# A change to a kernel

A Trainium2 kernel in raw Bass. Each change is traced through the code before it is run; then its result is given, and at the end why.

## The inputs

From the reference program:

~~~python
D_MODEL = 1024
BATCH = 1
SEQ = 1024
DEPTH = 1
HEAD_DIM = 64
NSA_HEADS = D_MODEL // (2 * HEAD_DIM)
FOX_HEADS = D_MODEL // (2 * HEAD_DIM)
NSA_KV_HEADS = max(1, NSA_HEADS // 4)
NSA_HPG = NSA_HEADS // NSA_KV_HEADS
NSA_WIDTH = NSA_HEADS * HEAD_DIM
FOX_WIDTH = FOX_HEADS * HEAD_DIM
MIX_WIDTH = NSA_WIDTH + FOX_WIDTH
KV_WIDTH = NSA_KV_HEADS * HEAD_DIM
CMP_BLOCK = 32
CMP_STRIDE = 16
CMP_HIDDEN = 2 * HEAD_DIM
SEL_BLOCK = 64
N_SELECT = 16
WINDOW = 512
NSA_Q_BLOCK = 64
FOX_Q_BLOCK = 128
ROPE_THETA = 500000.0
ROPE_DIM = HEAD_DIM // 4
N_GROUPS = 4
EXPERTS_PER_GROUP = 4
N_EXPERTS = N_GROUPS * EXPERTS_PER_GROUP
TOP_K_IN_GROUP = 2
D_EXPERT = D_MODEL // 2
PLE_DIM = 256
EPS = 1e-6
NEG_INF = -1e30
FORCE_BONUS = 1e4
IN_SPLITS = (NSA_WIDTH, KV_WIDTH, KV_WIDTH, KV_WIDTH, KV_WIDTH, KV_WIDTH, KV_WIDTH,
             3 * NSA_HEADS, FOX_WIDTH, FOX_WIDTH, FOX_WIDTH, FOX_HEADS)
IN_COLS = sum(IN_SPLITS)
kernel_name = 'hymba_nsa_fox_hmoe_layer'
~~~

The reference program's inputs, by name, type and shape:

~~~text
x: float32 [1, 1024, 1024]
p: float32 [1, 1, 1024, 256]
positions: int32 [1, 1024]
g_mix: float32 [1, 1024]
w_in: float32 [1, 1024, 2848]
b_nsa_gate: float32 [1, 24]
b_forget: float32 [1, 8]
pe_cmp_k: float32 [1, 32, 64]
w_cmp_k1: float32 [1, 2048, 128]
w_cmp_k2: float32 [1, 128, 64]
pe_cmp_v: float32 [1, 32, 64]
w_cmp_v1: float32 [1, 2048, 128]
w_cmp_v2: float32 [1, 128, 64]
beta_nsa: float32 [1, 512]
beta_fox: float32 [1, 512]
w_out: float32 [1, 1024, 1024]
g_ffn: float32 [1, 1024]
w_group: float32 [1, 1024, 4]
b_group: float32 [1, 4]
w_router: float32 [1, 1024, 16]
b_router: float32 [1, 16]
w_gate_e: float32 [1, 16, 1024, 512]
w_up_e: float32 [1, 16, 1024, 512]
w_down_e: float32 [1, 16, 512, 1024]
g_ple: float32 [1, 1024]
w_ple_gate: float32 [1, 1024, 1024]
b_ple_gate: float32 [1, 1024]
w_ple_proj: float32 [1, 256, 1024]
g_final: float32 [1024]
~~~

## The kernel

This version passes the check below. Parts that the changes do not touch are left out, as marked.

~~~python
import itertools
from contextlib import ExitStack
import numpy as np
import concourse.bass as bass
from concourse import mybir
F32 = mybir.dt.float32
F32R = mybir.dt.float32r
BF16 = mybir.dt.bfloat16
I32 = mybir.dt.int32
U32 = mybir.dt.uint32
ALU = mybir.AluOpType
ACT = mybir.ActivationFunctionType
X = mybir.AxisListType.X
P = 128
D = 1024
S = 1024
KD = D // P
NT = S // P
HD = 64
NH = 8
# ... lines 21 to 52 left out
R_MIN, R_CUM = HD, HD + 3
def constants():
# ... lines 55 to 83 left out
    for b in range(3):
        c[R_MIN + b, K_ROW + b] = -1.0
# ... lines 86 to 123 left out
def stage_project(nc, a, K, T):
# ... lines 125 to 127 left out
    with Scope(nc, "prj") as sc:
# ... lines 129 to 214 left out
        def stores_before(n):
            return sum(1 for m in range(n % 2, n, 2) if FIXED[m][1] is not None)
        def rope_nth(n):
            return sum(1 for m in range(n) if FIXED[m][2])
# ... lines 219 to 221 left out
        with sc.block() as block:
            @block.sync
            def _(sp):
# ... lines 225 to 257 left out
                for n, cols in enumerate(VCH):
# ... lines 259 to 265 left out
                    if n == 1:
# ... lines 267 to 270 left out
                        for half in range(2):
                            sp.dma_start(k_raw0[half * HD:(half + 1) * HD, :], T["feat"][6, 0:HD, :]).then_inc(T["k_in0"], 16)
                        for half in range(2):
                            sp.dma_start(q_raw0[half * HD:(half + 1) * HD, :], T["feat"][0, 0:HD, :]).then_inc(T["q_in0"], 16)
                    if n == 0:
                        sp.wait_ge(k_roped, 1)
                        for g in range(GROUPS):
                            for half in range(2):
                                sp.dma_start(kc_dup[half * HD:(half + 1) * HD, g, :],
# ... lines 280 to 325 left out
            def _(act):
# ... lines 327 to 405 left out
                for n in range(3):
# ... lines 407 to 411 left out
                    w = sum(x[1] for x in VCH[n])
# ... lines 413 to 429 left out
            def _(dve):
# ... lines 431 to 561 left out
                def v_split(n, part):
                    w = sum(x[1] for x in VCH[n])
# ... lines 564 to 601 left out
                for n in range(3):
                    w = sum(x[1] for x in VCH[n])
# ... lines 604 to 615 left out
            def _(pe):
# ... lines 617 to 703 left out
                for n in range(3):
# ... lines 705 to 709 left out
                    w = sum(x[1] for x in VCH[n])
# ... lines 711 to 722 left out
CAUSAL, NEAR, BLOCKS, FOX = "causal", "near", "blocks", "fox"
LEFT = ([(0, 0, 4)], [(1, 1, 4), (3, 3, 4)], [(2, 2, 4)])
BANKS = {
    CAUSAL: (LEFT, ([(0, 4, 8)], [(1, 4, 8)], [(2, 4, 8)], [(3, 4, 8)], [(4, 4, 8)], [(5, 5, 8), (7, 7, 8)], [(6, 6, 8)])),
    NEAR: (LEFT, ([(3, 4, 8)], [(4, 4, 8)], [(2, 4, 7), (0, 4, 5)], [(5, 5, 8), (7, 7, 8)], [(1, 4, 6), (6, 6, 8)])),
# ... lines 728 to 730 left out
MINIMA = {
    CAUSAL: ([(0, 0, 1, 0), (2, 0, 3, 0)], [(1, 0, 2, 0), (5, 4, 6, 3)], [(3, 0, 4, 0)], [(4, 0, 4, 0)], [(5, 0, 4, 0)],
             [(6, 0, 4, 0)], [(7, 0, 4, 0)], [(4, 4, 5, 3), (6, 4, 7, 3)], [(7, 4, 8, 3)]),
    NEAR: ([(0, 0, 1, 1), (2, 0, 3, 1)], [(1, 0, 2, 1)], [(3, 0, 4, 1)], [(4, 0, 4, 1)], [(5, 1, 5, 1)], [(6, 2, 6, 1)],
           [(7, 3, 7, 1)], [(4, 4, 5, 4), (5, 5, 6, 4), (6, 6, 7, 4), (7, 7, 8, 4)]),
    BLOCKS: ([(q, 0, 1, 2) for q in range(4)], [(q, 0, 1, 2) for q in range(4, 8)]),
}
MINIMA[FOX] = MINIMA[CAUSAL]
M_FAR, M_DIAG, M_CMP = 0, 4, 5
def mask_of(branch, kb, q):
    if branch == BLOCKS:
        return M_CMP + q
    return M_DIAG if q == kb else M_FAR if branch == NEAR and q == kb + WB else None
def stage_attention(nc, a, K, T):
    with Scope(nc, "att") as sc:
        HEADS = 2 * NH
        QS, RAW, ST, MX, PT, TM = 3, 2, 2, 4, 3, 2
        held = [K[n][:, s].rearrange("p k n -> p (k n)") for n in ("w_raw", "w_hi", "w_lo") for s in range(2)]
        k_raw, q_raw = ([first, sc.sb(f"{n}1", [P, S])] for n, first in (("k_raw", held[0]), ("q_raw", held[1])))
        q_one = [held[3], *(sc.sb(f"q_one{s}", [P, S], F32R) for s in range(1, QS))]
        q_two = [sc.sb(f"q_two{s}", [P, S], F32R) for s in range(QS)]
        k_one, k_two, w_one = ([first, sc.sb(f"{n}1", [P, S], F32R)]
                               for n, first in (("k_one", held[5]), ("k_two", held[2]), ("w_one", held[4])))
        w_two = [sc.sb(f"w_two{g}", [P, S], F32R) for g in range(GROUPS)]
        x_one, x_two = (sc.sb(n, [P, S], F32R) for n in ("x_one", "x_two"))
        fox_keys = [(k_one[0], k_two[0], w_one[0]), (x_one, x_two, w_two[0]), (k_one[1], k_two[1], w_one[1])]
        prob = sc.sb("prob", [P, PT, 512])
        mx = [sc.sb(f"mx{s}", [P, NT * 5]) for s in range(2)]
        mT = [sc.sb(f"mT{s}", [3 * NT, P], F32R) for s in range(2)]
        wt = sc.sb("wt", [P, 2, 4])
        tmp = sc.sb("tmp", [P, TM, 4, HD])
        ps_s = sc.ps("ps_s", [P, ST, 512])
        ps_m = sc.ps("ps_m", [P, MX, 512])
        ps_o = sc.ps("ps_o", [P, 2, 512])
        q_in, k_in = [T["q_in0"], sc.sem("q_in1")], [T["k_in0"], sc.sem("k_in1")]
        gk_hi, q_hi, q_lo = (T[n] for n in ("gk_hi", "q_hi", "q_lo"))
        two_in = [sc.sem(f"two_in{s}") for s in range(QS)]
        row_in = [sc.sem(f"row_in{s}") for s in range(QS)]
        row_rest = [sc.sem(f"row_rest{s}") for s in range(QS)]
        key_in = [sc.sem(f"key_in{s}") for s in range(QS)]
        (gk_lo, fk_hi, fk_lo, row_set, third_set, scored, expd, weighed, min_scored, min_taken,
         joined, min_turned, min_copied, o_part, o_made, added, own_dve) = (
            sc.sem(n) for n in ("gk_lo", "fk_hi", "fk_lo", "row_set", "third_set", "scored",
                                "expd", "weighed", "min_scored", "min_taken", "joined", "min_turned", "min_copied",
                                "o_part", "o_made", "added", "own_dve"))
        c = K["c"]
        def branches(i):
            return (CAUSAL, NEAR, BLOCKS) if i < NH else (FOX,)
        units = [(i, br, half) for i in range(HEADS) for br in branches(i) for half in range(2)]
        banks = [(u, n) for u, (i, br, half) in enumerate(units) for n in range(len(BANKS[br][half]))]
        NB = len(banks)
        def pieces(b):
            u, n = banks[b]
            out, at = [], 0
            for kb, qa, qb in BANKS[units[u][1]][units[u][2]][n]:
                out.append((kb, qa, qb, at))
                at += (qb - qa) * P
            return out, at
        def head_of(b):
            return units[banks[b][0]][0]
        bank_end = [sum(1 for b in range(NB) if head_of(b) <= i) for i in range(HEADS)]
        unit_end = [sum(1 for b in range(NB) if banks[b][0] <= u) for u in range(len(units))]
        minima = [[(br, n) for br in branches(i) for n in range(len(MINIMA[br]))] for i in range(HEADS)]
        min_end = [sum(len(m) for m in minima[:i + 1]) for i in range(HEADS)]
        min_first = [e - len(m) for e, m in zip(min_end, minima)]
        now_at, turn_at = [[] for _ in range(NB)], [None] * NB
        for i in range(HEADS - 1):
            first = bank_end[i - 1] if i else 0
            lo, hi = max(0, first - 2), first + (13 if i < NH else 4)
            ahead = 0 if i else MX - 1
            n = len(minima[i + 1]) - ahead
            for x in range(lo, hi):
                now_at[x] += [(i + 1, ahead + m)
                              for m in range(-(-n * (x - lo) // (hi - lo)), -(-n * (x + 1 - lo) // (hi - lo)))]
            turn_at[hi + 1] = i + 1
        def ring_before(kind, i, m):
            order = [("min", k, x) for k in range(HEADS) for x in [*range(len(minima[k])), "rows"]]
            at = order.index((kind, i, m))
            if at < MX:
                return None
            _, k, x = order[at - MX]
            if x == "rows":
                return min_copied, k + 1
            return min_taken, min_first[k] + x + 1
        def place(i, m):
            before = sum(len(minima[k]) + 1 for k in range(i))
# ... lines 817 to 826 stand in the diff
            @block.sync
            def _(sp):
                def load_q(i):
                    h = i % NH
                    row = h // 2 if i < NH else 8 + h // 2
                    for half in range(2):
                        sp.dma_start(q_raw[i % RAW][half * HD:(half + 1) * HD, :],
                                     feat_half(row, h % 2)).then_inc(q_in[i % RAW], 16)
                def load_k(n, row, part):
                    for half in range(2):
                        sp.dma_start(k_raw[n % RAW][half * HD:(half + 1) * HD, :],
                                     feat_half(row, part)).then_inc(k_in[n % RAW], 16)
                def load_raw(i):
                    if i >= RAW:
                        sp.wait_ge(q_lo, i - RAW + 1)
                    load_q(i)
                    if i >= NH:
                        f = i - NH
                        if f >= RAW:
                            sp.wait_ge(fk_lo, f - RAW + 1)
                        else:
                            sp.wait_ge(gk_lo, 3 + f)
                        load_k(i, 12 + f // 2, f % 2)
                def second(i):
                    s = i % QS
                    sp.wait_ge(q_hi, i + 1)
                    sp.dma_start(q_two[s][0:HD, :].bitcast(F32), q_one[s][0:HD, :].bitcast(F32)).then_inc(two_in[s], 16)
                    if i >= NH:
                        f = i - NH
                        one, two, three = fox_keys[f % QS]
                        sp.wait_ge(fk_hi, f + 1)
                        sp.dma_start(three[0:HD, :].bitcast(F32), one[0:HD, :].bitcast(F32)).then_inc(key_in[f % QS], 16)
                        sp.wait_ge(third_set, min(f, QS - 1) + 1)
                        for t in (two, three):
                            sp.dma_start(t[R_CUM:R_CUM + 2, :].bitcast(F32), T["cum"][f]).then_inc(key_in[f % QS], 16)
                def rows(i):
                    sp.wait_ge(min_copied, i + 1)
# ... lines 864 to 870 stand in the diff
                load_q(1)
                second(0)
                for n in range(2):
                    sp.wait_ge(gk_lo, n + 1)
                    load_k(n, 6 + n, 1)
                second(1)
                load_raw(2)
                rows(0)
                w_d = a["w_out"].rearrange("l (k p) n -> (l k) p n", p=P)
                for i in range(HEADS):
                    if i == NH:
                        half = NH * HD
# ... lines 883 to 888 stand in the diff
                    if i + 3 < HEADS:
                        load_raw(i + 3)
                    if i + 2 < HEADS:
                        second(i + 2)
                    if i + 1 < HEADS:
                        rows(i + 1)
            @block.gpsimd
            def _(pool):
                def q_rest(i):
                    pool.wait_ge(q_hi, i + 1)
                    q = q_one[i % QS][HD:P, :]
                    nc.gpsimd.tensor_tensor(q, q_raw[i % RAW][HD:P, :], q.bitcast(F32), ALU.subtract).then_inc(q_lo, 1)
# ... lines 901 to 914 stand in the diff
                    nc.gpsimd.tensor_copy(out[HD:P, :], c[HD:P, K_ROW + col:K_ROW + col + 1].to_broadcast((P - HD, S))
                                          ).then_inc(row_set, 1)
                pattern(0, k_two[0], 0)
                pattern(1, q_two[0], 3)
                pattern(2, w_two[0], 1)
                pattern(3, q_two[1], 3)
                pool.wait_ge(q_lo, 1)
                pool.wait_ge(row_set, 4)
                q_rest(1)
                pattern(4, k_two[1], 0)
                pattern(5, q_two[2], 3)
                pattern(6, w_two[1], 1)
                pattern(7, x_two, 0)
                for n, (hi, lo) in enumerate(((k_one[1], k_two[1]), (w_one[1], w_two[1]))):
                    pool.wait_ge(gk_hi, 3 + n)
                    pool.wait_ge(gk_lo, 2 + n)
                    pool.wait_ge(row_set, 8)
                    nc.gpsimd.tensor_tensor(lo[0:HD, :], k_raw[n][0:HD, :], hi[0:HD, :].bitcast(F32),
                                            ALU.subtract).then_inc(gk_lo, 1)
                def add(u, n):
                    i, br, half = units[u]
                    o = K["o"][:, 4 * half:4 * half + 4, i * HD:(i + 1) * HD]
                    pool.wait_ge(o_part, n + 1)
                    if br == BLOCKS:
                        pool.wait_ge(added, n - 1)
                    nc.gpsimd.tensor_tensor(o, o, tmp[:, n % TM], ALU.add).then_inc(added, 1)
                    pool.wait_ge(added, n + 1)
                def rows_rest(i):
                    pool.wait_ge(min_copied, i + 1)
# ... lines 944 to 960 stand in the diff
                            n += 1
                            if br == NEAR and half == 0:
                                rows_rest(i + 1)
            @block.tensor
            def _(pe):
                ident = c[:, K_ID:K_ID + P]
                def operands(i, br):
                    g, s = i // (NH // GROUPS), i % QS
                    if br == CAUSAL:
                        return k_one[g], k_two[g], lambda kb: K["vsw"][:, kb, g, :]
                    if br == NEAR:
                        return w_one[g], w_two[g], lambda kb: K["vsw"][:, kb, GROUPS + g, :]
                    if br == BLOCKS:
                        return K["kc_hi"][:, g, :], K["kc_lo"][:, g, :], lambda kb: K["vc"][:, g, :]
                    f = i - NH
                    return fox_keys[f % QS][0], fox_keys[f % QS][1], lambda kb: K["vb"][:, kb, f, :]
                def ready_for_minima(i):
                    pe.wait_ge(q_lo, i + 1)
                    if i == 0:
                        pe.wait_ge(gk_hi, 1)
                    if i == NH // GROUPS:
                        pe.wait_ge(gk_hi, 4)
                    if i >= NH:
                        f = i - NH
                        pe.wait_ge(two_in[i % QS], 16 * (i // QS + 1))
                        pe.wait_ge(key_in[f % QS], 48 * (f // QS + 1))
                        if f < QS:
                            pe.wait_ge(third_set, f + 1)
                def minimum(i, m):
                    br, n = minima[i][m]
                    if m == 0:
                        ready_for_minima(i)
                    if i == 0 and br == NEAR and n == 0:
                        pe.wait_ge(gk_hi, 2)
                    free = ring_before("min", i, m)
                    if free:
                        pe.wait_ge(*free)
                    out, at = ps_m[:, place(i, m), :], 0
                    keys = fox_keys[(i - NH) % QS][2] if br == FOX else operands(i, br)[0]
                    for q, ka, kb, _ in MINIMA[br][n]:
                        lhs = (q_two if br == FOX else q_one)[i % QS][:, q * P:(q + 1) * P]
                        last = nc.tensor.matmul(out[:, at:at + (kb - ka) * P], lhs, keys[:, ka * P:kb * P], start=at == 0,
                                                stop=True, skip_group_check=True)
                        at += (kb - ka) * P
                    last.then_inc(min_scored, 1)
                def turn(i):
                    pe.wait_ge(joined, i + 1)
                    free = ring_before("min", i, "rows")
                    pe.wait_ge(*free)
                    rows = rows_of(i) * NT
                    nc.tensor.transpose(ps_m[0:rows, place(i, "rows"), 0:P],
                                        mx[i % 2][:, 0:rows],
                                        ident).then_inc(min_turned, 1)
                def score(b):
                    i, br, half = units[banks[b][0]]
                    one, two, _ = operands(i, br)
                    first_of_head = b == 0 or head_of(b - 1) != i
                    if i == 0 and br in (CAUSAL, NEAR) and banks[b][1] == 0 and half == 0:
                        pe.wait_ge(gk_lo, 1 if br == CAUSAL else 2)
                        pe.wait_ge(row_set, 4)
                    if i == NH // GROUPS and first_of_head:
                        pe.wait_ge(gk_lo, 4)
                        pe.wait_ge(row_set, 7)
                    if i >= NH and first_of_head:
                        pe.wait_ge(fk_lo, i - NH + 1)
                    if b >= ST:
                        pe.wait_ge(expd, b - ST + 1)
                    out, first, masks = ps_s[:, b % ST, :], True, []
                    parts = pieces(b)[0]
                    for kb, qa, qb, at in parts:
                        nc.tensor.matmul(out[:, at:at + (qb - qa) * P], one[:, kb * P:(kb + 1) * P],
                                         q_one[i % QS][:, qa * P:qb * P], start=first, stop=False, skip_group_check=True)
                        first = False
                        masks += [(at + (q - qa) * P, mask_of(br, kb, q)) for q in range(qa, qb)
                                  if mask_of(br, kb, q) is not None]
                    if first_of_head:
                        pe.wait_ge(two_in[i % QS], 16 * (i // QS + 1))
                        pe.wait_ge(row_in[i % QS], rows_in(i))
                        if i:
                            pe.wait_ge(row_rest[i % QS], rest_in(i))
                    masked = [at for at, _ in masks]
                    for kb, qa, qb, at in parts:
                        own = any(at <= x < at + (qb - qa) * P for x in masked)
                        last = nc.tensor.matmul(out[:, at:at + (qb - qa) * P], two[:, kb * P:(kb + 1) * P],
                                                q_two[i % QS][:, qa * P:qb * P], start=False, stop=not own,
                                                skip_group_check=True)
                    if not masks:
                        last.then_inc(scored, 1)
                    return masks
                def mask_score(b, masks):
                    for at, col in masks:
                        last = nc.tensor.matmul(ps_s[:, b % ST, at:at + P], K["maskb"][:, col * P:(col + 1) * P],
                                                K["identb"][:], start=False, stop=True, skip_group_check=True)
                    if masks:
                        last.then_inc(scored, 1)
                def weigh(b):
                    u = banks[b][0]
                    i, br, half = units[u]
                    value = operands(i, br)[2]
                    first_of_unit = b == 0 or banks[b - 1][0] != u
                    pe.wait_ge(expd, b + 1)
                    if first_of_unit and u >= 2:
                        pe.wait_ge(o_made, u - 1)
                    first, final = first_of_unit, unit_end[u] == b + 1
                    parts = pieces(b)[0]
                    for kb, qa, qb, at in parts:
                        for q in range(qa, qb):
                            end = final and (kb, q) == (parts[-1][0], qb - 1)
                            last = nc.tensor.matmul(ps_o[:, u % 2, (q % 4) * HV:(q % 4 + 1) * HV],
                                                    prob[:, b % PT, at + (q - qa) * P:at + (q - qa + 1) * P], value(kb),
                                                    start=first, stop=end, skip_group_check=True)
                            first = False
                    last.then_inc(weighed, 1)
                for m in range(len(minima[0])):
                    minimum(0, m)
                turn(0)
                for m in range(MX - 1):
                    minimum(1, m)
                mask_score(0, score(0))
                for b in range(NB):
                    left = score(b + 1) if b + 1 < NB else []
                    for k, m in now_at[b]:
                        minimum(k, m)
                    mask_score(b + 1, left)
                    if turn_at[b]:
                        turn(turn_at[b])
                    weigh(b)
            @block.scalar
            def _(act):
                def q_round(i):
                    act.wait_ge(q_in[i % RAW], 32 * (i // RAW + 1))
                    if i >= QS:
                        act.wait_ge(scored, bank_end[i - QS])
                    nc.scalar.activation(q_one[i % QS][:], q_raw[i % RAW][:], ACT.Copy).then_inc(q_hi, 1)
                def group_round(n, out):
                    act.wait_ge(k_in[n % RAW], 32 * (n // RAW + 1))
                    nc.scalar.activation(out[:], k_raw[n % RAW][:], ACT.Copy).then_inc(gk_hi, 1)
                def fox_round(f):
                    act.wait_ge(k_in[f % RAW], 32 * (f // RAW + 3))
                    nc.scalar.activation(fox_keys[f % QS][0][:], k_raw[f % RAW][:], ACT.Copy).then_inc(fk_hi, 1)
                def rows_out(i):
                    act.wait_ge(min_turned, i + 1)
                    if i >= 2:
                        act.wait_ge(row_in[(i - 2) % QS], rows_in(i - 2))
                    if i >= 3:
                        act.wait_ge(row_rest[(i - 2) % QS], rest_in(i - 2))
# ... lines 1107 to 1112 stand in the diff
                    if b >= PT:
                        act.wait_ge(weighed, b - PT + 1)
                    nc.scalar.activation(prob[:, b % PT, 0:w], ps_s[:, b % ST, 0:w], ACT.Exp, scale=-1.0).then_inc(expd, 1)
                group_round(1, w_one[0])
                q_round(1)
                group_round(2, k_one[1])
                group_round(3, w_one[1])
                rows_out(0)
                act.wait_ge(min_copied, 1)
                act.wait_ge(row_set, 2)
                for q in range(NT // 2, NT):
                    act.dma_start(q_two[0][R_MIN:R_MIN + 3, q * P:(q + 1) * P].bitcast(F32),
                                  mT[0][q * 3:(q + 1) * 3, :].bitcast(F32)).then_inc(row_in[0], 16)
                exps(0)
                for b in range(NB):
                    i = head_of(b)
                    j = b - (bank_end[i - 1] if i else 0)
                    if b + 1 < NB:
                        exps(b + 1)
                    if j == 1 and i + 2 < HEADS:
                        q_round(i + 2)
                        if i + 2 >= NH:
                            fox_round(i + 2 - NH)
                    if turn_at[b]:
                        rows_out(turn_at[b])
            @block.vector
            def _(dve):
                own = Tally(own_dve)
                def first_keys(n, one, two):
                    dve.wait_ge(gk_hi, 1 if n == 0 else 2)
                    nc.vector.tensor_tensor(two[0:HD, :], k_raw[n][0:HD, :], one[0:HD, :].bitcast(F32),
                                            ALU.subtract).then_inc(gk_lo, 1)
                def minimum(i, m):
                    br, n = minima[i][m]
                    if m == 0 and i >= 2:
                        dve.wait_ge(min_turned, i - 1)
                    dve.wait_ge(min_scored, min_first[i] + m + 1)
                    at, p, rows = 0, ps_m[:, place(i, m), :], rows_of(i)
                    for q, ka, kb, col in MINIMA[br][n]:
                        w, low = (kb - ka) * P, (q * rows + col if col < 3 else 3 * NT + 2 * q + col - 3)
                        low = mx[i % 2][:, low:low + 1]
                        first, final = mask_of(br, ka, q), mask_of(br, kb - 1, q)
                        if first is None and final is None:
                            last = nc.vector.tensor_reduce(low, p[:, at:at + w], X, ALU.min)
                        else:
                            mask_at = (final + 1) * P - w if final is not None else first * P
                            last = nc.vector.tensor_tensor_reduce(p[:, at:at + w], p[:, at:at + w],
                                                                  K["maskb"][:, mask_at:mask_at + w], 1.0, -2.0 * NEG,
                                                                  ALU.add, ALU.min, low)
                        at += w
                    last.then_inc(min_taken, 1)
                def join(i):
                    dve.wait_ge(min_taken, min_end[i])
                    rows = rows_of(i)
                    cols = min(rows, 2)
                    m = mx[i % 2][:, 0:rows * NT].rearrange("p (q c) -> p q c", c=rows)[:, 4:8, 0:cols]
                    second = mx[i % 2][:, 3 * NT:].rearrange("p (q c) -> p q c", c=2)[:, 4:8, 0:cols]
                    nc.vector.tensor_tensor(m, m, second,
                                            ALU.min).then_inc(joined, 1)
                parts = 0
                def leave(u):
                    nonlocal parts
                    i, br, half = units[u]
                    p = ps_o[:, u % 2, 0:4 * HV].rearrange("p (q d) -> p q d", q=4)
                    w = wt[:, u % 2, :]
                    qs = slice(4 * half, 4 * half + 4)
                    dve.wait_ge(weighed, unit_end[u])
                    own.inc(nc.vector.reciprocal(w, p[:, :, HD]))
                    own.wait(dve)
                    if i < NH:
                        gate = i * 3 + (1 if br == CAUSAL else 2 if br == NEAR else 0)
                        own.inc(nc.vector.tensor_tensor(w, w, K["gate"][:, qs, gate], ALU.mult))
                        own.wait(dve)
                    if br == BLOCKS and half == 0:
                        own.inc(nc.vector.tensor_tensor(w[:, 0:1], w[:, 0:1], c[:, K_VALID:K_VALID + 1], ALU.mult))
                        own.wait(dve)
                    wide = w.unsqueeze(2).to_broadcast((P, 4, HD))
                    if br in (CAUSAL, FOX):
                        nc.vector.tensor_tensor(K["o"][:, qs, i * HD:(i + 1) * HD], p[:, :, 0:HD], wide,
                                                ALU.mult).then_inc(o_made, 1)
# ... lines 1193 to 2276 left out
~~~

## The check

Each version is built for the chip and then run in the instruction-level simulator with its race detector on. The run must end, and the outputs must be finite and agree with the reference within bounds. A version can fail by a data race, a semaphore race, a deadlock, NaN or inf, wrong values, a read of memory that it has not written, or a refusal by the build. The simulator fills memory that was never written with NaN and refuses most reads of bytes that still belong to an earlier tile.

## Change 1, to the kernel above

~~~diff
--- before.py
+++ after.py
@@ -817,10 +817,16 @@
             return (before + (len(minima[i]) if m == "rows" else m)) % MX
         def rows_of(i):
             return 3 if i < NH else 1
+        def sp_rows(i):
+            return NT // 2 if i < NH else 3
+        def act_rows(i):
+            return range(NT // 2, NT) if i == 0 else range(3, 5) if i >= NH else range(0)
+        def pool_rows(i):
+            return range(0) if i == 0 else range(NT // 2, NT) if i < NH else range(5, NT)
         def rows_in(i):
-            return sum(16 * (NT // 2 if k else NT) for k in range(i % QS, i + 1, QS))
+            return sum(16 * (sp_rows(k) + len(act_rows(k))) for k in range(i % QS, i + 1, QS))
         def rest_in(i):
-            return sum(16 * NT // 2 for k in range(i % QS, i + 1, QS) if k)
+            return sum(16 * len(pool_rows(k)) for k in range(i % QS, i + 1, QS))
         def feat_half(row, half):
             return T["feat"][row, half * HD:(half + 1) * HD, :]
         with sc.block() as block:
@@ -864,7 +870,7 @@
                     if i < QS:
                         sp.wait_ge(row_set, 2 * i + 2)
                     rows = rows_of(i)
-                    for q in range(NT // 2):
+                    for q in range(sp_rows(i)):
                         sp.dma_start(q_two[i % QS][R_MIN:R_MIN + rows, q * P:(q + 1) * P].bitcast(F32),
                                      mT[i % 2][q * rows:(q + 1) * rows, :].bitcast(F32)).then_inc(row_in[i % QS], 16)
                 load_k(1, 7, 0)
@@ -883,6 +889,9 @@
                         sp.dma_start(K["cos"][:, 0:half], a["beta_nsa"].to_broadcast((P, half))).then_inc(T["vec_in"], 16)
                         sp.dma_start(K["cos"][:, half:D], a["beta_fox"].to_broadcast((P, half))).then_inc(T["vec_in"], 16)
                         sp.dma_start(K["sin"][:], a["g_ffn"].to_broadcast((P, D))).then_inc(T["vec_in"], 16)
+                    if i > NH:
+                        sp.wait_ge(row_in[i % QS], rows_in(i))
+                        sp.wait_ge(row_rest[i % QS], rest_in(i))
                     if NH < i <= NH + WRING:
                         k = i - NH - 1
                         sp.dma_start(K["w_out"][:, k, :], w_d[k]).then_inc(T["w_out_in"][k], 16)
@@ -901,14 +910,14 @@
                     pool.wait_ge(q_lo, i + 1)
                 def k_rest(f):
                     one, two, three = fox_keys[f % QS]
-                    if f < QS:
-                        pool.wait_ge(scored, bank_end[NH - 1 - QS + f])
-                        nc.gpsimd.memset(three[HD:P, :].bitcast(F32), 0.0).then_inc(third_set, 1)
-                        pool.wait_ge(third_set, f + 1)
                     pool.wait_ge(fk_hi, f + 1)
                     nc.gpsimd.tensor_tensor(two[0:HD, :], k_raw[f % RAW][0:HD, :], one[0:HD, :].bitcast(F32),
                                             ALU.subtract).then_inc(fk_lo, 1)
                     pool.wait_ge(fk_lo, f + 1)
+                def third(f):
+                    pool.wait_ge(scored, bank_end[NH - 1 - QS + f])
+                    nc.gpsimd.memset(fox_keys[f][2][HD:P, :].bitcast(F32), 0.0).then_inc(third_set, 1)
+                    pool.wait_ge(third_set, f + 1)
                 def pattern(n, out, col):
                     if n:
                         pool.wait_ge(row_set, n)
@@ -944,17 +953,19 @@
                     if i < QS:
                         pool.wait_ge(row_set, 2 * i + 2)
                     rows = rows_of(i)
-                    for q in range(NT // 2, NT):
+                    for q in pool_rows(i):
                         pool.dma_start(q_two[i % QS][R_MIN:R_MIN + rows, q * P:(q + 1) * P].bitcast(F32),
                                        mT[i % 2][q * rows:(q + 1) * rows, :].bitcast(F32)).then_inc(row_rest[i % QS], 16)
                 n = 0
                 for i in range(HEADS):
                     if i + 2 < HEADS:
                         q_rest(i + 2)
-                        if i + 2 >= NH:
-                            k_rest(i + 2 - NH)
                     if i >= NH and i + 1 < HEADS:
                         rows_rest(i + 1)
+                    if i + 2 < HEADS and i + 2 >= NH:
+                        k_rest(i + 2 - NH)
+                    if NH - QS <= i < NH:
+                        third(i - (NH - QS))
                     for u, (head, br, half) in enumerate(units):
                         if head == i and br in (NEAR, BLOCKS):
                             add(u, n)
@@ -1107,6 +1118,11 @@
                     rows = rows_of(i) * NT
                     nc.scalar.activation(mT[i % 2][0:rows, :], ps_m[0:rows, place(i, "rows"), 0:P],
                                          ACT.Copy).then_inc(min_copied, 1)
+                    if i >= NH:
+                        act.wait_ge(min_copied, i + 1)
+                        for q in act_rows(i):
+                            act.dma_start(q_two[i % QS][R_MIN:R_MIN + 1, q * P:(q + 1) * P].bitcast(F32),
+                                          mT[i % 2][q:q + 1, :].bitcast(F32)).then_inc(row_in[i % QS], 16)
                 def exps(b):
                     w = pieces(b)[1]
                     act.wait_ge(scored, b + 1)
~~~

### Trace

1. The diff, in order.
- Helpers: `sp_rows`, `act_rows` and `pool_rows` are new. `rows_in` and `rest_in` are rebuilt on them (thresholds of `row_in`, `row_rest`).
- SP `rows(i)`: the loop covers `range(sp_rows(i))`.
- SP main loop: for `i > NH`, two waits are added, on `row_in[i % QS]` and `row_rest[i % QS]`.
- Pool `k_rest`: it loses the memset of `three[HD:P]`, the `scored` wait and the `third_set` wait. A new `third(f)` holds them.
- Pool `rows_rest`: the loop covers `pool_rows(i)`.
- Pool main loop: for `i >= NH`, `rows_rest(i + 1)` now precedes `k_rest`. `third(i - 5)` runs at i = 5, 6, 7.
- ACT `rows_out`: for `i >= NH` it waits on its own copy, then issues two DMAs from `mT` into `q_two`, counted on `row_in`.

2. Do the row shares cover 0..7 exactly once?
- Head 0: SP 0..3, ACT `range(4, 8)` (the existing prologue loop issues these), Pool none.
- Heads 1..7: SP 0..3, Pool 4..7.
- Heads 8..15: SP 0..2, ACT 3..4, Pool 5..7.

Each case adds to eight. The prologue still issues head 0's ACT part, and the new ACT block is limited to `i >= NH`, so nothing is issued twice.

3. Thresholds by hand.
- `rows_in(0)` = 16*(4+4) = 128, as before.
- `rows_in(3)` = 128+64 = 192.
- `rows_in(8)`, slot 2, k = 2, 5, 8: 64+64+16*5 = 208; `rest_in(8)` = 64+64+48 = 176.
- `rows_in(15)`, slot 0, k = 0, 3, 6, 9, 12, 15: 128+64+64+80*3 = 496; `rest_in(15)` = 0+64+64+48*3 = 272.

These equal the DMAs issued at 16 apiece.

4. Could head i+3's increments meet a wait meant for head i on the same slot? SP `rows(i + 3)` waits `min_copied >= i + 4`. That copy is in ACT's `rows_out(i + 3)`, which follows `rows_out(i + 2)`, where ACT waited for `row_in[i % QS] >= rows_in(i)` and `row_rest[i % QS] >= rest_in(i)`. Pool's DMAs wait for the same `min_copied`, and ACT's own come after it. Head i is therefore full before any increment of head i+3, so no semaphore race arises here.

5. The new ACT DMAs read `mT`, written by the preceding ACTIVATE. The added `act.wait_ge(min_copied, i + 1)` waits for its completion. The destination is one fp32-sized row at partition R_MIN = 64, 128 columns, and `mT[i % 2][q:q + 1, :]` has the same shape. ACT may issue DMAs. PE has finished scoring head i-3 before `turn(i)`, whose `min_turned` ACT waited on, so the old readers of that `q_two` slot are done.

6. Can the new SP waits deadlock? At i = 9, SP issued its own part of `rows(9)` in iteration 8. ACT's part follows `turn(9)`. In head 8, `hi = first + 4`, so the turn comes at bank j = 5. Pool's part is `rows_rest(9)` in Pool iteration 8, after `q_rest(10)`, which needs `q_hi` 11; that comes from ACT at j = 1 of head 8, with raw data loaded by SP at iteration 7. Of what SP still owes, `second(11)` feeds `minimum(11, ·)` from the last banks of head 9 on. None of the producers needs it. At i = 15 nothing is left for SP to load after the waits. The cycle does not exist.

7. Does `rows_rest(i + 1)` before `k_rest` block anything? In Pool iteration 8, `rows_rest(9)` waits for the copy after j = 5 of head 8. `k_rest(2)` then supplies `fk_lo` 3, needed by head 10's first score. PE reaches j = 5 of head 8 with `fk_lo` 1 from Pool iteration 6. SP's `load_raw(12)` needs `fk_lo >= 3` at its iteration 9, and Pool provides that without needing head 12. This is closed by the one-head lead.

8. The moved memset. `third(f)` clears `fox_keys[f][2][HD:P]` after `scored >= bank_end[NH - 1 - QS + f]`, i.e. `bank_end[4 + f]`. The targets come from `fox_keys`:
- f = 0, Pool iteration 5: `w_one[0]`. Its NEAR readers are heads 0..3 (g = i // 4). The wait covers heads 0..4. Safe.
- f = 1, iteration 6: `w_two[0]`, readers heads 0..3; the wait covers heads 0..5. Safe.
- f = 2, iteration 7: `w_one[1]`, readers heads 4..7. The wait is `bank_end[6]`, which covers heads 0..6 only.

Is anything else holding f = 2 back until head 7's NEAR scores are done?

9. Pool iteration 7 in order: `q_rest(9)` waits `q_hi >= 10`; `k_rest(1)` waits `fk_hi >= 2`; then `third(2)`. ACT produces both at `j == 1` of head 7 (`q_round(9)`, `fox_round(1)`). Head 7's units run CAUSAL, NEAR, BLOCKS, and CAUSAL alone has 3+7 = 10 banks, so j = 1 is well before NEAR. The `add` calls of head 7, whose `o_part` waits depend on NEAR being weighed, come after `third(2)`. Earlier adds concern heads up to 6.

In the version before, `k_rest(2)` ran at i = 8, after all adds of head 7. That program order covered head 7; the printed `scored` threshold never did. Moving the memset drops it.

10. Does PE really read the cleared bytes? `operands(7, NEAR)` returns `w_one[1], w_two[1]`, and `score` passes `one[:, kb * P:(kb + 1) * P]`, all 128 partitions. So Pool writes `w_one[1][64:128]` while head 7's NEAR matmuls read it, with no wait either way: `third_set` is waited by PE only for FOX heads. Engines run independently and only semaphores order them. If the memset lands first, the low half of the query correction meets zero keys, which is finite but shifts scores.

11. Remaining place: SP `second(10)` at iteration 8 writes `three[0:HD]` after `fk_hi >= 3`, and ACT's `q_round(10)` before it waits `scored >= bank_end[7]`. That half stays ordered; only the memset is exposed.

12. Forecast: row counts, semaphore thresholds and progress hold. `third(2)` has an unordered write against head 7's NEAR reads of `w_one[1]` on every schedule. The race detector should report this before any value comparison; altered values would be the secondary effect.

Verdict before the run: it fails with a data race (chance of passing: 4 in 100).

### Result

The version failed with a data race.

~~~text
RaceCondition: Single-core race (core 0)
READ(att_w_one1) without proper synchronization with prior op WRITE(att_w_one1) which is Pool instruction #118, but this READ is only synchronized with Pool instructions through #113.
Prior Instruction I-2676 :  PL Memset wait:S[att_scored]>=140 out=[dt.float32@att_w_one1_set+65536:[[1024, 64], [1, 1024]]] mode=Const constant=0  update:S[att_third_set]++1
Current Instruction I-4734 :  PE Matmult wait:S[att_expd]>=149 out=[dt.float32@att_ps_s_set:[[1024, 128], [1, 512]]] in=[dt.float32r@att_q_one1_set:[[1024, 128], [1, 512]], dt.float32r@att_w_one1_set:[[1024, 128], [1, 128]]] start_tensor_calc=True stop_tensor_calc=False tile_size=(128, 128) tile_position=(0, 0) 
~~~

## Trying a fix

Steps 8 to 10 found this fault: I-2676 is the `third(2)` memset of `w_one[1]`, released at `att_scored` 140, while I-4734 is a head 7 NEAR read on PE, ordered with Pool only through #113. A repair must put head 7's scores first without withholding the adds that PE needs.

~~~diff
--- before.py
+++ after.py
@@ -916,5 +916,5 @@
                     pool.wait_ge(fk_lo, f + 1)
                 def third(f):
-                    pool.wait_ge(scored, bank_end[NH - 1 - QS + f])
+                    pool.wait_ge(scored, bank_end[NH - QS + f])
                     nc.gpsimd.memset(fox_keys[f][2][HD:P, :].bitcast(F32), 0.0).then_inc(third_set, 1)
                     pool.wait_ge(third_set, f + 1)
@@ -965,6 +965,4 @@
                     if i + 2 < HEADS and i + 2 >= NH:
                         k_rest(i + 2 - NH)
-                    if NH - QS <= i < NH:
-                        third(i - (NH - QS))
                     for u, (head, br, half) in enumerate(units):
                         if head == i and br in (NEAR, BLOCKS):
@@ -973,4 +971,6 @@
                             if br == NEAR and half == 0:
                                 rows_rest(i + 1)
+                    if NH - QS <= i < NH:
+                        third(i - (NH - QS))
             @block.tensor
             def _(pe):
~~~

The three memsets now wait for `bank_end[5]`, `bank_end[6]` and `bank_end[7]`, so head 7's reads of `w_one[1]` precede the last. Raising the threshold alone would delay head 7's adds, which would stand behind it; each call therefore follows its head's adds. `third_set` still reaches 3 before `rows_rest(9)`, in time for `second(10)`. The remaining risk is a second fault in the new row shares or their waits, which looks small. Chance of passing: 89 in 100.

The patched version passed the check.

The run confirms the repair in the simulator only; it was not run on a chip. It cures the fault: head 7's scores now precede the `w_one[1]` memset. It orders more than needed. The last NEAR score would do, but the patch also waits for BLOCKS, and it delays f = 0 and f = 1, whose old thresholds sufficed. The memsets lose their place before their head's adds. Neither the new threshold nor the new place was run alone.

## Why change 1 failed

The deciding rule is in the Trainium skill's architecture overview: engines run in parallel and only semaphores order them. Before the change the same low threshold stood in `k_rest(2)`, run at Pool iteration 8, and earlier waits in Pool's program order protected the tile. `q_rest(10)` ahead of it waits for `q_hi` 11, which ACT gives only after `q_round(10)` has waited for `scored` at `bank_end[7]`; head 7's `add` calls also stood ahead of it. A chip is exposed too: `score` reads all 128 partitions of `one`, so an early memset replaces live key rows with zeros. That value error is not run.

The trace in hindsight. The forecast was right, by the true cause. Steps 8 and 9 decided it. The recounted thresholds hold: 208 and 176 for head 8, 496 and 272 for head 15. Step 6's "At i = 15 nothing is left for SP to load after the waits" rests on `WRING`, which is not printed: a `w_out` load could follow. Step 9's ordering by `o_part` also leans on left-out Vector lines. The failing run does not settle step 6's freedom from deadlock or step 7's order; the patched version keeps those lines and ran to the end in the simulator.

To carry over. When a buffer-reusing write is moved earlier on its engine, check that the waits that still stand ahead of it, its own threshold included, cover the last reader of every tile it can target, because the old place in program order may have been covering a threshold that was too low.
